# A change to a kernel

A Trainium2 kernel in raw Bass. Each change is traced through the code before it is run; then its result is given, and at the end why.

## The inputs

From the reference program:

~~~python
D_MODEL = 1024
BATCH = 1
SEQ = 1024
DEPTH = 1
HEAD_DIM = 64
N_Q_HEADS = D_MODEL // HEAD_DIM
N_KV_HEADS = N_Q_HEADS // 4
GQA_GROUP = N_Q_HEADS // N_KV_HEADS
ATTN_WIDTH = N_Q_HEADS * HEAD_DIM
KV_WIDTH = N_KV_HEADS * HEAD_DIM
WINDOW = 128
BLOCK = 128
CONV_WIDTH = D_MODEL
CONV_K = 3
D_FF = -(-8 * D_MODEL // (3 * 256)) * 256
SPLIT_SIZES = (ATTN_WIDTH, KV_WIDTH, KV_WIDTH, CONV_WIDTH, CONV_WIDTH, CONV_WIDTH, D_MODEL, D_MODEL)
IN_WIDTH = sum(SPLIT_SIZES)
SPLIT_POINTS = np.cumsum(SPLIT_SIZES)[:-1].tolist()
ALPHA = (2.0 * DEPTH) ** 0.25
BETA = (8.0 * DEPTH) ** -0.25
LN_EPS = 1e-5
NEG_INF = -1e30
kernel_name = "hybrid_shortconv_swa_sink_alibi_deepnorm"
_drawn_inputs = setup_inputs
def setup_inputs(seed: int = 0) -> dict:
    key = jax.random.key(seed)
    ks = jax.random.split(key, 13)
    f32 = jnp.float32
    x = jax.random.normal(ks[0], (BATCH, SEQ, D_MODEL), f32)
    w_in = jax.random.normal(ks[1], (DEPTH, D_MODEL, IN_WIDTH), f32) * D_MODEL ** -0.5
    conv_w = jax.random.normal(ks[2], (DEPTH, CONV_K, CONV_WIDTH), f32) * CONV_K ** -0.5
    attn_sinks = jax.random.normal(ks[3], (DEPTH, N_Q_HEADS), f32) * 0.5
    w_out = jax.random.normal(ks[4], (DEPTH, D_MODEL, D_MODEL), f32) * (D_MODEL ** -0.5 * BETA)
    ln1_g = 1.0 + 0.02 * jax.random.normal(ks[5], (DEPTH, D_MODEL), f32)
    ln1_b = 0.02 * jax.random.normal(ks[6], (DEPTH, D_MODEL), f32)
    w_gate = jax.random.normal(ks[7], (DEPTH, D_MODEL, D_FF), f32) * D_MODEL ** -0.5
    w_up = jax.random.normal(ks[8], (DEPTH, D_MODEL, D_FF), f32) * D_MODEL ** -0.5
    w_down = jax.random.normal(ks[9], (DEPTH, D_FF, D_MODEL), f32) * (D_FF ** -0.5 * BETA)
    ln2_g = 1.0 + 0.02 * jax.random.normal(ks[10], (DEPTH, D_MODEL), f32)
    ln2_b = 0.02 * jax.random.normal(ks[11], (DEPTH, D_MODEL), f32)
    return {"x": x, "w_in": w_in, "conv_w": conv_w, "attn_sinks": attn_sinks, "w_out": w_out,
            "ln1_g": ln1_g, "ln1_b": ln1_b, "w_gate": w_gate, "w_up": w_up, "w_down": w_down,
            "ln2_g": ln2_g, "ln2_b": ln2_b}
def setup_inputs(seed=0):
    import zlib
    import numpy as np
    out = dict(_drawn_inputs(seed))
    spreads = {}
    factors = {'attn_sinks': 7.906, 'ln2_g': 2.923, 'ln2_b': 2.83}
    for name, (base, spread) in spreads.items():
        noise = np.random.default_rng([zlib.crc32(name.encode()), seed]).standard_normal(out[name].shape)
        drawn = base * np.exp(spread * noise) if base else spread * noise
        out[name] = __import__('jax').numpy.asarray(drawn.astype(out[name].dtype))
    for name, factor in factors.items():
        out[name] = (out[name] * factor).astype(out[name].dtype)
    return out
~~~

## The kernel

This version passes the check below. Parts that the changes do not touch are left out, as marked.

~~~python
from contextlib import ExitStack
import numpy as np
import concourse.bass as bass
from concourse import mybir
F32 = mybir.dt.float32
F32R = mybir.dt.float32r
ALU = mybir.AluOpType
ACT = mybir.ActivationFunctionType
AX_X = mybir.AxisListType.X
P = 128
D = 1024
S = 1024
DT = D // P
HALF = 512
HD = 64
NQ, NKV = 16, 4
G = NQ // NKV
NB = S // P
DFF = 2816
FT = DFF // P
NG = FT // 2
ALPHA = 2.0 ** 0.25
EPS = 1e-5
NEG = -1e30
SCALE = HD ** -0.5
COL_Q, COL_K, COL_V = 0, D, D + NKV * HD
COL_CB = COL_V + NKV * HD
COL_CC, COL_CH, COL_GC, COL_GA = (COL_CB + D * n for n in (1, 2, 3, 4))
PRO_TILES = 4
TILES = [("q", 0), ("q", 1), ("ga", 0), ("ga", 1)] + [(x, j) for j in (0, 1) for x in ("cc", "ch", "gc", "cb")]
NT = len(TILES)
IN_TILES = PRO_TILES + NKV * NT
OUT_TILES = 2 * DT
COLS = {"q": COL_Q, "ga": COL_GA, "cc": COL_CC, "ch": COL_CH, "cb": COL_CB, "gc": COL_GC}
def head_schedule():
    first = 4
    steps = []
    for u in range(2 * NT):
        v = u - first
        if v >= 2 and v % 2 == 0 and (v - 2) // 2 < NB:
            steps.append(("scores", (v - 2) // 2))
        steps.append(("unit", u))
        if v >= 3 and v % 2 == 1 and (v - 3) // 2 < NB:
            steps.append(("turn", (v - 3) // 2))
        if v >= 4 and v % 2 == 0 and (v - 4) // 2 < NB:
            steps.append(("values", (v - 4) // 2))
    return steps
STEPS = head_schedule()
SOFT = 8
def turned(n, kb):
    return 0 if n == 0 else 2 * n - 1 + kb
NTURN = 2 * NB - 1
def build(nc, x, w_in, conv_w, sinks, w_out, ln1_g, ln1_b, w_gate, w_up, w_down, ln2_g, ln2_b, out):
    ctx = ExitStack()
    with ctx:
        def sem(name):
            return ctx.enter_context(nc.semaphore(name))
        def sb(stack, name, shape, dt=F32):
            return stack.enter_context(nc.sbuf_tensor(name, shape, dt))
        act_hi = sb(ctx, "act_hi", [P, DT, S], F32R)
        act_lo = sb(ctx, "act_lo", [P, DT, S], F32R)
        res = sb(ctx, "res", [P, DT, S])
        raw = sb(ctx, "raw", [P, 2, DT, P])
        w_hi = sb(ctx, "w_hi", [P, 2, DT, P], F32R)
        w_lo = sb(ctx, "w_lo", [P, 2, DT, P], F32R)
        ident = sb(ctx, "ident", [P, P])
        mean_of = sb(ctx, "mean_of", [P, P])
        cw = sb(ctx, "cw", [P, DT, 3])
        snk = sb(ctx, "snk", [P, NQ])
        lng = sb(ctx, "lng", [P, DT])
        lnb = sb(ctx, "lnb", [P, DT])
        std = sb(ctx, "std", [P, NB // 2])
        inv = sb(ctx, "inv", [P, NB // 2])
        eps = sb(ctx, "eps", [P, 1])
        with ExitStack() as st:
            q_st = sb(st, "q_st", [P, G, S], F32R)
            pt_hi = sb(st, "pt_hi", [P, 2, G * P], F32R)
            pt_lo = sb(st, "pt_lo", [P, 2, G * P], F32R)
            prob = sb(st, "prob", [P, G, 2 * P])
            ks_hi = sb(st, "ks_hi", [P, S], F32R)
            ks_lo = sb(st, "ks_lo", [P, S], F32R)
            vs = sb(st, "vs", [P, NB, 2 * HD], F32R)
            bias = sb(st, "bias", [P, G, 2 * P])
            negdist = sb(st, "negdist", [P, 2 * P])
            mask = sb(st, "mask", [P, 2 * P])
            ccs = sb(st, "ccs", [P, S])
            tga = sb(st, "tga", [P, 2, S])
# ... lines 88 to 108 left out
        ln2_rows = sb(late, "ln2_rows", [P, 2, D])
        sb(late, "spare", [P, HALF])
        raw_b = sb(late, "raw_b", [P, 2, DT, P])
# ... lines 112 to 114 left out
                m_hi.append(sb(st, f"m_hi{h}", [P, DT, HALF], F32R))
                m_lo.append(sb(st, f"m_lo{h}", [P, DT, HALF], F32R))
        with ExitStack() as st:
            w_hi_b = sb(st, "w_hi_b", [P, 2, DT, P], F32R)
            w_lo_b = sb(st, "w_lo_b", [P, 2, DT, P], F32R)
            wd_hi = sb(st, "wd_hi", [P, 2, D], F32R)
            wd_lo = sb(st, "wd_lo", [P, 2, D], F32R)
            raw_d = sb(st, "raw_d", [P, 2, D])
            hid_hi = sb(st, "hid_hi", [P, 2, S], F32R)
            hid_lo = sb(st, "hid_lo", [P, 2, S], F32R)
            tanh_g = sb(st, "tanh_g", [P, 2, HALF])
            hid = sb(st, "hid", [P, 2, HALF])
        with ExitStack() as st:
            ost = sb(st, "ost", [P, 4, D])
            bn = sb(st, "bn", [P, 2, 2, 6])
            mv = sb(st, "mv", [P, 2, 2])
            neg_mean = sb(st, "neg_mean", [P, 2])
            std2 = sb(st, "std2", [P, 2])
            inv2 = sb(st, "inv2", [P, 2])
        ps = ctx.enter_context(nc.psum_tensor("ps", [P, 8, HALF], F32))
        SCORE, TURN, OUT = 3, 5, 7
        scores_ps = ps[:, SCORE:SCORE + 2, :].rearrange("p b (g k) -> p (b g) k", k=2 * P)
        x_in = [sem(f"x_in{i}") for i in range(NB)]
        params_in = sem("params_in")
        w_in_s = [sem(f"w_landed{i}") for i in range(2)]
        tables = sem("tables")
        x_turned, x_hi_s, x_lo_s = sem("x_turned"), sem("x_hi_done"), sem("x_lo_done")
        w_hi_s, w_lo_s = sem("w_hi_done"), sem("w_lo_done")
        unit_s = sem("unit_done")
        k_copied, v_copied, v_turned, v_kept = sem("k_copied"), sem("v_copied"), sem("v_turned"), sem("v_kept")
        prep_act, prep_dve = sem("head_prep_act"), sem("head_prep_dve")
# ... lines 146 to 153 left out
        out_s, res_s = sem("out_unit_done"), sem("res_tile_done")
        acc_s, cen_s, sq_s = sem("channel_sum_step"), sem("centred"), sem("squared")
        even_s, odd_s, stat_s = sem("even_squares_step"), sem("odd_squares_step"), sem("stat_done")
        std_s, inv_s, norm_s = sem("std_done"), sem("inverse_done"), sem("normalised")
        n_hi_s, n_lo_s, scaled_s = sem("norm_hi_done"), sem("norm_lo_done"), sem("residual_scaled")
        fw_in = [sem(f"ffn_w_landed{i}") for i in range(6)]
        fw_hi_s, fw_lo_s = sem("ffn_w_hi_done"), sem("ffn_w_lo_done")
        f_s, d_s = sem("gate_up_unit_done"), sem("down_unit_done")
        silu_s, hid_s, add_s = sem("silu_act_step"), sem("hidden_step"), sem("down_added")
        rows_in = sem("ln2_rows_in")
        ot_s, bn_s, std2_s, inv2_s = sem("rows_turned"), sem("row_stats_step"), sem("row_std_done"), sem("row_inverse_done")
        rcen_s, rgam_s, rout_s = sem("rows_centred"), sem("rows_scaled"), sem("rows_done")
        stored = [sem(f"stored{i}") for i in range(4)]
        block = ctx.enter_context(nc.Block())
        def half(h):
            return slice(h * HALF, (h + 1) * HALF)
        def blk(n):
            return slice(n * P, (n + 1) * P)
        def fp(ap):
            return ap.bitcast(F32)
        def unit_bank(u):
            return u % 3
        def consumed(k, u):
            kind, j = TILES[u // 2]
            h = u % 2
            if kind == "q":
                return q_lo_s, 8 * k + 4 * j + 2 * h + 2
            if kind == "ga":
                return ga_s, 4 * k + 2 * j + h + 1
            if kind == "cc":
                return cc_s, 4 * k + 2 * j + h + 1
            if kind == "gc":
                return gc_s, 4 * k + 2 * j + h + 1
            return conv_s, 24 * k + 12 * j + (4 * h + 1 if kind == "ch" else 11 + h)
        def ffn_raw(s):
            return raw_b[:, s] if s < 2 else raw[:, s - 2] if s < 4 else raw_d[:, s - 4]
        def ffn_hi(s):
            return w_hi_b[:, s] if s < 2 else w_hi[:, s - 2] if s < 4 else wd_hi[:, s - 4]
        def ffn_lo(s):
            return w_lo_b[:, s] if s < 2 else w_lo[:, s - 2] if s < 4 else wd_lo[:, s - 4]
        def out_slot(v):
            return 4 + v % 2 if v in (10, 11, 14, 15) else 2 + v % 2
        def out_slot_free(v):
            return v - 1 if v < 10 else DT if v < 12 else v - 3
        def out_hi(v):
            hi = ffn_hi(out_slot(v))
            return hi if v not in (10, 11, 14, 15) else hi.rearrange("p (t c) -> p t c", c=P)
        def out_lo(v):
            lo = ffn_lo(out_slot(v))
            return lo if v not in (10, 11, 14, 15) else lo.rearrange("p (t c) -> p t c", c=P)
        OB = 4
        MEAN, VAR, INV = 6, 7, 5
        ROW_BANKS = [0, 2, 0, 2, 4, 6, 0, 2]
        def row_banks(i):
            return ps[:, ROW_BANKS[i]:ROW_BANKS[i] + 2, :]
        @block.sync
        def _(sp):
            def load_w(tile_slot, w, col):
                src = w[0, :, bass.ds(col, P)].rearrange("(t p) c -> p t c", p=P)
                sp.dma_start(raw[:, tile_slot], src).then_inc(w_in_s[tile_slot], 16)
            for i in range(4):
                sp.dma_start(xs[:, i, :], x[0, blk(i), :]).then_inc(x_in[i], 16)
            load_w(0, w_in, COL_K)
            for i in range(4, NB):
                sp.dma_start(xs[:, i, :], x[0, blk(i), :]).then_inc(x_in[i], 16)
            load_w(1, w_in, COL_K + P)
            with nc.allow_non_contiguous_dma(reason="per-channel parameters, loaded once"):
                sp.dma_start(snk[:], sinks[0:1, :].partition_broadcast(P)).then_inc(params_in, 16)
                for t in range(3):
                    sp.dma_start(cw[:, :, t], conv_w[0, t].rearrange("(m p) -> p m", p=P)).then_inc(params_in, 16)
                for dst, src in ((lng, ln1_g), (lnb, ln1_b)):
                    sp.dma_start(dst[:], src[0].rearrange("(m p) -> p m", p=P)).then_inc(params_in, 16)
            for t in (2, 3):
                sp.wait_ge(w_lo_s, t - 1)
                load_w(t % 2, w_in, COL_V + P * (t - 2))
            with sp.Fori(0, NKV) as k:
                for i, (kind, j) in enumerate(TILES):
                    sp.wait_ge(w_lo_s, k * NT + (PRO_TILES + i - 1))
                    load_w(i % 2, w_in, k * (2 * P) + (COLS[kind] + P * j))
            def load_ffn(g, s):
                if s < 4:
                    w = (w_gate, w_up)[s % 2]
                    src = w[0, :, bass.ds(g * (2 * P) + P * (s // 2), P)].rearrange("(t p) c -> p t c", p=P)
                else:
                    src = w_down[0, bass.ds(g * (2 * P) + P * (s - 4), P), :]
                sp.dma_start(ffn_raw(s), src).then_inc(fw_in[s], 16)
            for v in range(OUT_TILES):
                sp.wait_ge(w_lo_s, IN_TILES + v - 1)
                load_w(v % 2, w_out, P * (v % DT))
                if v == DT:
                    sp.wait_ge(merge_s, 2 * NKV)
                    load_ffn(0, 0)
                    load_ffn(0, 1)
            for s in (2, 3):
                sp.wait_ge(w_lo_s, IN_TILES + OUT_TILES - 3 + s)
                load_ffn(0, s)
            sp.wait_ge(out_s, OUT_TILES)
            load_ffn(0, 4)
            load_ffn(0, 5)
            with sp.Fori(1, NG) as g:
                for s in range(6):
                    sp.wait_ge(fw_lo_s, g * 6 + (s - 5))
                    load_ffn(g, s)
            sp.wait_ge(scaled_s, 2 * DT)
            for n, row in enumerate((ln2_g, ln2_b)):
                sp.dma_start(ln2_rows[:, n, :], row[0:1, :].partition_broadcast(P)).then_inc(rows_in, 16)
            for i in range(NB):
                sp.wait_ge(rout_s, i + 1)
                sp.dma_start(out[0, blk(i), :], ost[:, i % 4, :]).then_inc(stored[i % 4], 16)
            for i in range(4):
                sp.wait_ge(stored[i], 16 * NB // 4)
        @block.gpsimd
        def _(pool):
            pool.memset(ident[:], 0.0).then_inc(tables, 1)
            pool.wait_ge(tables, 1)
            pool.affine_select(out=ident[:], in_=ident[:], compare_op=ALU.not_equal, fill=1.0, base=0,
                               pattern=[[-1, P]], channel_multiplier=1).then_inc(tables, 1)
            pool.memset(mean_of[:], 1.0 / D).then_inc(tables, 1)
            pool.memset(eps[:], EPS).then_inc(tables, 1)
            pool.memset(u_pad[:, 0:2], 0.0).then_inc(tables, 1)
            pool.iota(negdist[:], pattern=[[1, 2 * P]], base=-P, channel_multiplier=-1,
                      allow_small_or_imprecise_dtypes=True).then_inc(tables, 1)
            pool.memset(mask[:], 0.0).then_inc(tables, 1)
            pool.wait_ge(tables, 7)
# ... lines 278 to 284 left out
            def low_part(count, slot):
                pool.wait_ge(w_hi_s, count)
                pool.tensor_tensor(w_lo[:, slot], raw[:, slot], fp(w_hi[:, slot]), ALU.subtract).then_inc(w_lo_s, 1)
            for t in range(6):
                low_part(t + 1, t % 2)
            def merge(k, h):
                pool.wait_ge(conv_s, k * 24 + (23 + h))
                pool.wait_ge(o_s, k * (3 * NB) + (3 * NB // 2) * (h + 1))
                both = res[:, bass.ds(k * 2, 2), half(h)]
                pool.tensor_tensor(both, both, tga[:, :, half(h)], ALU.add).then_inc(merge_s, 1)
            with pool.Fori(0, NKV) as k:
                for i in range(NT):
# ... lines 297 to 300 left out
            def ffn_low_part(g, s):
                pool.wait_ge(fw_hi_s, g * 6 + (s + 1))
                pool.tensor_tensor(ffn_lo(s), ffn_raw(s), fp(ffn_hi(s)), ALU.subtract).then_inc(fw_lo_s, 1)
            def channel_sum(q, m):
                if m == 0:
                    return
                pool.wait_ge(res_s, OB + DT * q + m + 1)
                first = res[:, 0, half(q)] if m == 1 else acc[:]
                if m == 1:
                    if q:
                        pool.wait_ge(stat_s, 1)
                else:
                    pool.wait_ge(acc_s, 7 * q + m - 1)
                pool.tensor_tensor(acc[:], first, res[:, m, half(q)], ALU.add).then_inc(acc_s, 1)
            def even_squares(q):
                for m in (2, 4, 6):
                    pool.wait_ge(sq_s, 8 * q + m + 1)
                    if m > 2:
                        pool.wait_ge(even_s, 3 * q + m // 2 - 1)
                    pool.tensor_tensor(sq_acc[:, 0], sq_acc[:, 0], sq[:, 0], ALU.add).then_inc(even_s, 1)
            def out_low_part(v):
                pool.wait_ge(w_hi_s, IN_TILES + v + 1)
                pool.tensor_tensor(out_lo(v), raw[:, v % 2], fp(out_hi(v)), ALU.subtract).then_inc(w_lo_s, 1)
# ... lines 324 to 340 left out
            ffn_low_part(0, 2)
            channel_sum(1, 6)
            ffn_low_part(0, 3)
            channel_sum(1, 7)
            even_squares(1)
            ffn_low_part(0, 4)
            ffn_low_part(0, 5)
            with pool.Fori(1, NG) as g:
                for s in range(6):
                    ffn_low_part(g, s)
            pool.wait_ge(rows_in, 32)
            for i in range(NB):
                pool.wait_ge(rgam_s, i + 1)
                pool.tensor_tensor(ost[:, i % 4, :], ost[:, i % 4, :], ln2_rows[:, 1, :], ALU.add).then_inc(rout_s, 1)
        @block.scalar
        def _(act):
            def high_part(landed, slot, free, count):
                act.wait_ge(w_in_s[slot], landed)
                if free is not None:
                    act.wait_ge(free, count)
                act.activation(w_hi[:, slot], raw[:, slot], ACT.Copy).then_inc(w_hi_s, 1)
            def x_high(i):
                act.wait_ge(x_turned, i + 1)
                st, cg = i // 2, i % 2
                act.activation(act_hi[:, 4 * cg:4 * cg + 4, blk(st)],
                               ps[:, 4 + i % 4, :].rearrange("p (c s) -> p c s", c=4), ACT.Copy).then_inc(x_hi_s, 1)
# ... lines 367 to 372 left out
            for n in range(2 * PRO_TILES):
# ... lines 374 to 376 left out
                if t < 2:
                    act.wait_ge(x_lo_s, 16)
                    for e in range(2):
                        for to in range(2):
                            act.activation(res[to * HD:(to + 1) * HD, 2 * (2 * t + e), half(h)],
                                           bank[e * HD:(e + 1) * HD, :], ACT.Copy).then_inc(k_copied, 1)
                else:
                    i = n - 4
                    if i >= 2:
                        act.wait_ge(v_turned, i - 1)
                    act.activation(yc[:, half(i % 2)], bank, ACT.Copy).then_inc(v_copied, 1)
                if h == 1:
                    high_part(16 * ((t + 2) // 2 + 1), t % 2, unit_s, n + 1)
            act.wait_ge(v_kept, 8)
            with act.Fori(0, NKV) as k:
                act.activation(ks_hi[:], res[:, bass.ds(k * 2, 1), :].rearrange("p a s -> p (a s)"), ACT.Copy).then_inc(prep_act, 1)
                act.activation(vs[:, :, 0:HD],
                               res[:, bass.ds(k * 2 + 1, 1), 0:NB * HD].rearrange("p a (b d) -> p (a b) d", b=NB),
# ... lines 395 to 443 left out
            def ffn_high_part(g, s, free, count):
                act.wait_ge(fw_in[s], (g + 1) * 16)
                act.wait_ge(free, count)
                act.activation(ffn_hi(s), ffn_raw(s), ACT.Copy).then_inc(fw_hi_s, 1)
            def squares(q, ms=range(DT)):
                for m in ms:
                    act.wait_ge(cen_s, 8 * q + m + 1)
                    if m >= 2 and 3 * q + (m - 2) // 2:
                        act.wait_ge((even_s, odd_s)[m % 2], 3 * q + (m - 2) // 2)
                    dst = sq_acc[:, m] if m < 2 else sq[:, m % 2]
                    act.activation(dst, res[:, m, half(q)], ACT.Square).then_inc(sq_s, 1)
            def root(q):
                act.wait_ge(stat_s, 3 * q + 2)
                act.activation(std[:], ps[:, VAR, 0:4], ACT.Sqrt, bias=eps[:]).then_inc(std_s, 1)
            def norm_high(q, ms):
                for m in ms:
                    act.wait_ge(norm_s, 8 * q + m + 1)
                    act.activation(act_hi[:, m, half(q)], res[:, m, half(q)], ACT.Identity,
                                   bias=lnb[:, m:m + 1]).then_inc(n_hi_s, 1)
            def out_high_part(v):
                act.wait_ge(w_in_s[v % 2], 16 * ((IN_TILES + v) // 2 + 1))
                act.wait_ge(out_s, out_slot_free(v))
                act.activation(out_hi(v), raw[:, v % 2], ACT.Copy).then_inc(w_hi_s, 1)
# ... lines 467 to 481 left out
            ffn_high_part(0, 3, out_s, 14)
            def silu(g, h, t):
                act.wait_ge(f_s, g * 8 + (4 * h + 2 * t + 1))
                if h:
                    act.wait_ge(hid_s, g * 12 + (3 * t + 1))
                act.activation(tanh_g[:, t], ps[:, 2 * t, :], ACT.Tanh, scale=0.5).then_inc(silu_s, 1)
                act.wait_ge(hid_s, g * 12 + (6 * h + 3 * t + 2))
                act.activation(hid_hi[:, t, half(h)], hid[:, t], ACT.Copy, scale=0.5).then_inc(silu_s, 1)
            squares(1)
            silu(0, 0, 0)
# ... lines 492 to 494 left out
            ffn_high_part(0, 4, out_s, OUT_TILES)
            ffn_high_part(0, 5, out_s, OUT_TILES)
            with act.Fori(0, NG - 1) as g:
                silu(g, 1, 0)
                silu(g, 1, 1)
                for s in range(4):
                    ffn_high_part(g + 1, s, f_s, g * 8 + 8)
                for s in (4, 5):
                    ffn_high_part(g + 1, s, d_s, g * 16 + 16)
                act.wait_ge(hid_s, g * 12 + 12)
                silu(g + 1, 0, 0)
                silu(g + 1, 0, 1)
            silu(NG - 1, 1, 0)
            silu(NG - 1, 1, 1)
            def row_centre(i):
                act.wait_ge(bn_s, 4 * i + 3)
                act.activation(std2[:, i % 2:i % 2 + 1], mv[:, i % 2, 1:2], ACT.Sqrt, bias=eps[:]).then_inc(std2_s, 1)
                act.wait_ge(bn_s, 4 * i + 4)
                if i >= 4:
                    act.wait_ge(stored[i % 4], 16 * (i // 4))
                act.activation(ost[:, i % 4, :].rearrange("p (b s) -> p b s", b=2), row_banks(i), ACT.Identity,
                               bias=neg_mean[:, i % 2:i % 2 + 1]).then_inc(rcen_s, 1)
            for i in range(NB):
                row_centre(i)
        @block.vector
        def _(dve):
            dve.wait_ge(tables, 13)
            for i in range(16):
                dve.wait_ge(x_hi_s, i + 1)
                st, cg = i // 2, i % 2
                dst = (slice(None), slice(4 * cg, 4 * cg + 4), blk(st))
                dve.tensor_tensor(act_lo[dst], ps[:, 4 + i % 4, :].rearrange("p (c s) -> p c s", c=4),
                                  fp(act_hi[dst]), ALU.subtract).then_inc(x_lo_s, 1)
            for i in range(4):
                j, h = i // 2, i % 2
                dve.wait_ge(v_turned, i + 1)
# ... lines 531 to 535 left out
            with dve.Fori(0, NKV) as k:
                def prep_done(n):
                    dve.wait_ge(prep_dve, k * 9 + n)
# ... lines 539 to 545 left out
                for g in range(G):
                    dve.scalar_tensor_tensor(out=bias[:, g], in0=negdist[:], scalar=slope[:, g:g + 1], in1=mask[:],
                                             op0=ALU.mult, op1=ALU.add).then_inc(prep_dve, 1)
                prep_done(6)
                dve.tensor_scalar(slope[:], slope[:], 2.0 ** (-8.0 * G / NQ), None, ALU.mult).then_inc(prep_dve, 1)
                dve.tensor_copy(snkc[:], snk[:, bass.ds(k * G, G)]).then_inc(prep_dve, 1)
                dve.tensor_copy(cwc[:], cw[:, bass.ds(k * 2, 2), :]).then_inc(prep_dve, 1)
                prep_done(9)
                def conv_done(j, n):
                    if 12 * j + n:
                        dve.wait_ge(conv_s, k * 24 + (12 * j + n))
                def unit(n):
                    kind, j = TILES[n // 2]
                    h = n % 2
# ... lines 560 to 592 left out
                def soft_done(n, step):
                    if SOFT * n + step:
                        dve.wait_ge(soft_s, k * (SOFT * NB) + (SOFT * n + step))
# ... lines 596 to 608 left out
                def normalise(n):
                    lo = P if n == 0 else 0
                    dve.wait_ge(exp_s, k * (5 * NB) + (5 * n + 5))
                    dve.tensor_tensor(rden[:], rsum[:], sink_e[:], ALU.add).then_inc(soft_s, 1)
                    soft_done(n, 6)
                    dve.reciprocal(rden[:], rden[:]).then_inc(soft_s, 1)
                    soft_done(n, 7)
                    dve.tensor_tensor(prob[:, :, lo:], prob[:, :, lo:],
                                      rden[:].rearrange("p (g o) -> p g o", o=1).broadcast_to([P, G, 2 * P - lo]),
                                      ALU.mult).then_inc(soft_s, 1)
                def gate_attention(n):
                    def o_done(i):
                        if 3 * n + i:
                            dve.wait_ge(o_s, k * (3 * NB) + (3 * n + i))
# ... lines 623 to 648 left out
            def mixer_low(h, m):
                dve.wait_ge(m_hi_s, DT * h + m + 1)
                dve.scalar_tensor_tensor(out=m_lo[h][:, m], in0=res[:, m, half(h)], scalar=0.5,
                                         in1=fp(m_hi[h][:, m]), op0=ALU.mult, op1=ALU.subtract).then_inc(m_lo_s, 1)
            def x_sum(h, m):
                dve.wait_ge(m_lo_s, DT * h + m + 1)
                dve.tensor_tensor(res[:, m, half(h)], fp(act_hi[:, m, half(h)]), fp(act_lo[:, m, half(h)]),
                                  ALU.add).then_inc(xsum_s, 1)
            def centre(q):
                def odd_squares(m):
                    dve.wait_ge(sq_s, 8 * q + m + 1)
                    if m > 3:
                        dve.wait_ge(odd_s, 3 * q + m // 2 - 1)
                    dve.tensor_tensor(sq_acc[:, 1], sq_acc[:, 1], sq[:, 1], ALU.add).then_inc(odd_s, 1)
# ... lines 663 to 670 left out
            def invert(q):
                dve.wait_ge(std_s, q + 1)
                dve.reciprocal(inv[:], std[:]).then_inc(inv_s, 1)
            def norm_low(q, m):
                dve.wait_ge(n_hi_s, 8 * q + m + 1)
                dve.scalar_tensor_tensor(out=act_lo[:, m, half(q)], in0=res[:, m, half(q)], scalar=lnb[:, m:m + 1],
                                         in1=fp(act_hi[:, m, half(q)]), op0=ALU.add,
                                         op1=ALU.subtract).then_inc(n_lo_s, 1)
            def normalise_half(q, ms):
                dve.wait_ge(stat_s, 3 * q + 3)
                dve.wait_ge(sq_s, 8 * q + 8)
                for m in ms:
                    tile = res[:, m, half(q)]
                    dve.scalar_tensor_tensor(out=tile, in0=tile, scalar=lng[:, m:m + 1], in1=ps[:, INV, :],
                                             op0=ALU.mult, op1=ALU.mult).then_inc(norm_s, 1)
                    if m > ms[0]:
                        norm_low(q, m - 1)
                norm_low(q, ms[-1])
            def scale_residual(q):
                dve.wait_ge(n_lo_s, 8 * q + 8)
                for m in range(DT):
                    dve.tensor_scalar(res[:, m, half(q)], res[:, m, half(q)], lnb[:, m:m + 1], ALPHA,
                                      ALU.add, ALU.mult).then_inc(scaled_s, 1)
# ... lines 694 to 696 left out
            for v in range(OUT_TILES):
# ... lines 698 to 702 left out
                dve.scalar_tensor_tensor(out=res[:, m, half(h)], in0=res[:, m, half(h)], scalar=ALPHA,
                                         in1=ps[:, v % OB, :], op0=ALU.mult, op1=ALU.add).then_inc(res_s, 1)
                if h == 0:
                    mixer_low(1, m)
# ... lines 707 to 714 left out
                if v == DT + 6:
                    scale_residual(0)
            def hidden(g, h, t):
                dve.wait_ge(silu_s, g * 8 + (4 * h + 2 * t + 1))
                if h:
                    dve.wait_ge(hid_s, g * 12 + (3 * t + 3))
                dve.scalar_tensor_tensor(out=hid[:, t], in0=tanh_g[:, t], scalar=1.0, in1=ps[:, 2 * t, :],
                                         op0=ALU.add, op1=ALU.mult).then_inc(hid_s, 1)
                dve.wait_ge(f_s, g * 8 + (4 * h + 2 * t + 2))
                dve.wait_ge(hid_s, g * 12 + (6 * h + 3 * t + 1))
                dve.tensor_tensor(hid[:, t], hid[:, t], ps[:, 2 * t + 1, :], ALU.mult).then_inc(hid_s, 1)
                dve.wait_ge(silu_s, g * 8 + (4 * h + 2 * t + 2))
                dve.scalar_tensor_tensor(out=hid_lo[:, t, half(h)], in0=hid[:, t], scalar=0.5,
                                         in1=fp(hid_hi[:, t, half(h)]), op0=ALU.mult,
                                         op1=ALU.subtract).then_inc(hid_s, 1)
            dve.wait_ge(res_s, OB + OUT_TILES)
            centre(1)
# ... lines 732 to 736 left out
            dve.wait_ge(scaled_s, 2 * DT)
            def add_down(g, v):
                h, m = v // DT, v % DT
                dve.wait_ge(d_s, g * 16 + (v + 1))
                dve.tensor_tensor(res[:, m, half(h)], res[:, m, half(h)], ps[:, 4 + v % 4, :],
                                  ALU.add).then_inc(add_s, 1)
            with dve.Fori(0, NG - 1) as g:
                hidden(g, 1, 0)
                hidden(g, 1, 1)
                for v in range(2 * DT):
                    add_down(g, v)
                dve.wait_ge(add_s, g * 16 + 16)
                dve.wait_ge(hid_s, g * 12 + 12)
                hidden(g + 1, 0, 0)
                hidden(g + 1, 0, 1)
            hidden(NG - 1, 1, 0)
            hidden(NG - 1, 1, 1)
            def row_stats(i):
                k = i % 2
                dve.wait_ge(ot_s, i + 1)
                for b in range(2):
                    dve.bn_stats(bn[:, k, b], row_banks(i)[:, b]).then_inc(bn_s, 1)
                dve.wait_ge(bn_s, 4 * i + 2)
                dve.bn_aggr(mv[:, k], bn[:, k].rearrange("p b s -> p (b s)")).then_inc(bn_s, 1)
                dve.wait_ge(bn_s, 4 * i + 3)
                dve.tensor_scalar(neg_mean[:, k:k + 1], mv[:, k, 0:1], -1.0, None, ALU.mult).then_inc(bn_s, 1)
            def row_scale(i):
                k = i % 2
                dve.wait_ge(std2_s, i + 1)
                dve.reciprocal(inv2[:, k:k + 1], std2[:, k:k + 1]).then_inc(inv2_s, 1)
                dve.wait_ge(rcen_s, i + 1)
                dve.wait_ge(inv2_s, i + 1)
                dve.scalar_tensor_tensor(out=ost[:, i % 4, :], in0=ost[:, i % 4, :], scalar=inv2[:, k:k + 1],
                                         in1=ln2_rows[:, 0, :], op0=ALU.mult, op1=ALU.mult).then_inc(rgam_s, 1)
            dve.wait_ge(rows_in, 32)
            for v in range(DT + 1):
                add_down(NG - 1, v)
            add_down(NG - 1, 9)
            row_stats(0)
            add_down(NG - 1, 10)
            add_down(NG - 1, 11)
            row_stats(1)
            row_scale(0)
            for v in range(12, 14):
                add_down(NG - 1, v)
            row_scale(1)
            for v in range(14, 16):
                add_down(NG - 1, v)
            for i in range(2, NB):
                row_stats(i)
                if i > 2:
                    row_scale(i - 1)
            row_scale(NB - 1)
        @block.tensor
        def _(pe):
            def product(bank, w_h, w_l, a_hi, a_lo, tiles, ready=None):
                for t in range(tiles):
                    if ready is not None:
                        ready(t)
                    pe.matmul(bank, w_h(t), a_hi(t), start=(t == 0), stop=False)
                    pe.matmul(bank, w_h(t), a_lo(t), start=False, stop=False)
                    last = pe.matmul(bank, w_l(t), a_hi(t), start=False, stop=(t == tiles - 1))
                return last
            def project(slot, h, bank, ready=None):
                return product(ps[:, bank, :], lambda t: w_hi[:, slot, t], lambda t: w_lo[:, slot, t],
                               lambda t: act_hi[:, t, half(h)], lambda t: act_lo[:, t, half(h)], DT, ready)
            pe.wait_ge(tables, 2)
            def turn_x(i):
                st, cg = i // 2, i % 2
                pe.wait_ge(x_in[st], 16)
                if i >= 4:
                    pe.wait_ge(x_lo_s, i - 3)
                for c in range(4):
                    last = pe.transpose(ps[:, 4 + i % 4, blk(c)], xs[:, st, blk(4 * cg + c)], ident[:])
                last.then_inc(x_turned, 1)
            def turn_v(i):
                pe.wait_ge(v_copied, i + 1)
                if i >= 2:
                    pe.wait_ge(v_kept, 2 * (i - 1))
                for b in range(4):
                    last = pe.transpose(ps[:, 3 + i % 2, blk(b)], yc[:, (i % 2) * HALF + b * P:(i % 2) * HALF + (b + 1) * P],
                                        ident[:])
                last.then_inc(v_turned, 1)
            for i in range(8):
                turn_x(i)
# ... lines 822 to 882 left out
            def mean(q):
                pe.wait_ge(acc_s, 7 * (q + 1))
                pe.matmul(ps[:, MEAN, :], mean_of[:], acc[:], start=True, stop=True).then_inc(stat_s, 1)
            def variance(q):
                pe.wait_ge(even_s, 3 * (q + 1))
                pe.wait_ge(odd_s, 3 * (q + 1))
                for b in range(4):
                    for part in range(2):
                        last = pe.matmul(ps[:, VAR, b:b + 1], sq_acc[:, part, blk(b)], mean_of[:, 0:1],
                                         start=(part == 0), stop=(part == 1))
                last.then_inc(stat_s, 1)
            def spread(q):
                pe.wait_ge(inv_s, q + 1)
                for b in range(4):
                    last = pe.matmul(ps[:, INV, blk(b)], inv[:, b:b + 1].broadcast_to([P, P]), ident[:],
                                     start=True, stop=True)
                last.then_inc(stat_s, 1)
            def weave(at, ready=None):
                def hook(t):
                    if ready is not None:
                        ready(t)
                    if t in at:
                        at[t]()
                return hook
            def project_out(h, v, w, bank, at={}):
                pe.wait_ge(w_lo_s, v + (IN_TILES + 1))
                pe.wait_ge(res_s, v + 1)
                return product(ps[:, bank, :], lambda t: out_hi(w)[:, t], lambda t: out_lo(w)[:, t],
                               lambda t: m_hi[h][:, t], lambda t: m_lo[h][:, t], DT,
                               weave(at, lambda t: pe.wait_ge(m_lo_s, DT * h + t + 1))).then_inc(out_s, 1)
            with pe.Fori(0, DT // OB) as i:
                for e in range(OB):
                    project_out(0, i * OB + e, e, e)
            for v in range(DT, 2 * DT):
                project_out(1, v, v, v % OB, {DT + 1: {0: lambda: mean(0)}, DT + 3: {4: lambda: variance(0)},
                                              DT + 4: {2: lambda: spread(0)}}.get(v, {}))
            def gate_up(g, h, s, ready=None):
                if h == 0:
                    pe.wait_ge(fw_lo_s, g * 6 + (s + 1))
                w_h, w_l = ffn_hi(s), ffn_lo(s)
                product(ps[:, s, :], lambda t: w_h[:, t], lambda t: w_l[:, t],
                        lambda t: act_hi[:, t, half(h)], lambda t: act_lo[:, t, half(h)], DT,
                        ready).then_inc(f_s, 1)
            def down(g, h, m):
                v = h * DT + m
                if m == 0:
                    pe.wait_ge(fw_lo_s, g * 6 + 6)
                    pe.wait_ge(hid_s, g * 12 + 6 * (h + 1))
                if v >= 4:
                    pe.wait_ge(add_s, g * 16 + (v - 3))
                product(ps[:, 4 + v % 4, :], lambda t: wd_hi[:, t, blk(m)], lambda t: wd_lo[:, t, blk(m)],
                        lambda t: hid_hi[:, t, half(h)], lambda t: hid_lo[:, t, half(h)], 2).then_inc(d_s, 1)
            head_hooks = {0: {4: lambda: mean(1)}, 2: {1: lambda: variance(1), 5: lambda: spread(1)}}
            for s in range(4):
                pe.wait_ge(res_s, OUT_TILES + s + 1)
                gate_up(0, 0, s, weave(head_hooks.get(s, {}),
                                       (lambda t: pe.wait_ge(n_lo_s, t + 1)) if s == 0 else None))
            def second_half(g):
                for s in range(4):
                    pe.wait_ge(hid_s, g * 12 + (3 * (s // 2) + 1 + s % 2))
                    gate_up(g, 1, s, (lambda t: pe.wait_ge(n_lo_s, DT + t + 1)) if s == 0 else None)
            with pe.Fori(0, NG - 1) as g:
                second_half(g)
                for h in range(2):
                    for m in range(DT):
                        down(g, h, m)
                for s in range(4):
                    pe.wait_ge(hid_s, g * 12 + (6 + 3 * (s // 2) + 1 + s % 2))
                    gate_up(g + 1, 0, s)
                pe.wait_ge(add_s, g * 16 + 2 * DT)
            second_half(NG - 1)
            for m in range(DT):
                down(NG - 1, 0, m)
            def turn_rows(i):
                pe.wait_ge(add_s, 16 * (NG - 1) + DT * (i // 4 + 1))
                if i >= 2:
                    pe.wait_ge(rcen_s, max(j for j in range(i) if ROW_BANKS[j] == ROW_BANKS[i]) + 1
                               if ROW_BANKS[i] in ROW_BANKS[:i] else 1)
                for c in range(DT):
                    last = pe.transpose(row_banks(i)[:, c // 4, blk(c % 4)], res[:, c, blk(i)], ident[:])
                last.then_inc(ot_s, 1)
            for m in range(DT):
                down(NG - 1, 1, m)
                if m in (1, 2):
                    turn_rows(m - 1)
            for i in range(2, NB):
                turn_rows(i)
_INS = ["x", "w_in", "conv_w", "attn_sinks", "w_out", "ln1_g", "ln1_b", "w_gate", "w_up", "w_down", "ln2_g", "ln2_b"]
def kernel(**inputs):
    import concourse.bacc as bacc
    from concourse.bass_utils import run_bass_kernel_spmd
    nc = bacc.Bacc("TRN2", target_bir_lowering=False, num_devices=1)
    arrays, args = {}, []
    for name in _INS:
        a = np.ascontiguousarray(inputs[name])
        arrays[f"in_{name}"] = a
        args.append(nc.dram_tensor(f"in_{name}", a.shape, mybir.dt.from_np(a.dtype), kind="ExternalInput").ap())
    out = nc.dram_tensor("out", (1, S, D), F32, kind="ExternalOutput").ap()
    build(nc, *args, out)
    r = run_bass_kernel_spmd(nc, [arrays], core_ids=[0])
    return r.results[0]["out"]
~~~

## The check

Each version is built for the chip and then run in the instruction-level simulator with its race detector on. The run must end, and the outputs must be finite and agree with the reference within bounds. A version can fail by a data race, a semaphore race, a deadlock, NaN or inf, wrong values, a read of memory that it has not written, or a refusal by the build. The simulator fills memory that was never written with NaN and refuses most reads of bytes that still belong to an earlier tile.

## Change 1, to the kernel above

~~~diff
--- before.py
+++ after.py
@@ -46,6 +46,8 @@
             steps.append(("values", (v - 4) // 2))
     return steps
 STEPS = head_schedule()
+LAST = [("unit", 0), ("rows", 0), ("unit", 1), ("silu", 0), ("rows", 1), ("unit", 2), ("rows", 2), ("unit", 3),
+        ("silu", 1)] + [("rows", i) for i in range(3, NB)]
 SOFT = 8
 def turned(n, kb):
     return 0 if n == 0 else 2 * n - 1 + kb
@@ -163,6 +165,7 @@
         rows_in = sem("ln2_rows_in")
         ot_s, bn_s, std2_s, inv2_s = sem("rows_turned"), sem("row_stats_step"), sem("row_std_done"), sem("row_inverse_done")
         rcen_s, rgam_s, rout_s = sem("rows_centred"), sem("rows_scaled"), sem("rows_done")
+        last_s = sem("last_half_row_done")
         stored = [sem(f"stored{i}") for i in range(4)]
         block = ctx.enter_context(nc.Block())
         def half(h):
@@ -203,7 +206,7 @@
             return lo if v not in (10, 11, 14, 15) else lo.rearrange("p (t c) -> p t c", c=P)
         OB = 4
         MEAN, VAR, INV = 6, 7, 5
-        ROW_BANKS = [0, 2, 0, 2, 4, 6, 0, 2]
+        ROW_BANKS = [4, 6, 4, 6, 0, 2, 4, 6]
         def row_banks(i):
             return ps[:, ROW_BANKS[i]:ROW_BANKS[i] + 2, :]
         @block.sync
@@ -257,11 +260,15 @@
             sp.wait_ge(scaled_s, 2 * DT)
             for n, row in enumerate((ln2_g, ln2_b)):
                 sp.dma_start(ln2_rows[:, n, :], row[0:1, :].partition_broadcast(P)).then_inc(rows_in, 16)
-            for i in range(NB):
+            for i in range(NB - 1):
                 sp.wait_ge(rout_s, i + 1)
                 sp.dma_start(out[0, blk(i), :], ost[:, i % 4, :]).then_inc(stored[i % 4], 16)
+            i = NB - 1
+            for b, half_done in enumerate((rout_s, last_s)):
+                sp.wait_ge(half_done, NB if b == 0 else 1)
+                sp.dma_start(out[0, blk(i), half(b)], ost[:, i % 4, half(b)]).then_inc(stored[i % 4], 16)
             for i in range(4):
-                sp.wait_ge(stored[i], 16 * NB // 4)
+                sp.wait_ge(stored[i], 16 * (NB // 4 + (i == 3)))
         @block.gpsimd
         def _(pool):
             pool.memset(ident[:], 0.0).then_inc(tables, 1)
@@ -350,8 +357,10 @@
                     ffn_low_part(g, s)
             pool.wait_ge(rows_in, 32)
             for i in range(NB):
+                cols = slice(0, HALF if i == NB - 1 else D)
                 pool.wait_ge(rgam_s, i + 1)
-                pool.tensor_tensor(ost[:, i % 4, :], ost[:, i % 4, :], ln2_rows[:, 1, :], ALU.add).then_inc(rout_s, 1)
+                pool.tensor_tensor(ost[:, i % 4, cols], ost[:, i % 4, cols], ln2_rows[:, 1, cols],
+                                   ALU.add).then_inc(rout_s, 1)
         @block.scalar
         def _(act):
             def high_part(landed, slot, free, count):
@@ -504,18 +513,22 @@
                 act.wait_ge(hid_s, g * 12 + 12)
                 silu(g + 1, 0, 0)
                 silu(g + 1, 0, 1)
-            silu(NG - 1, 1, 0)
-            silu(NG - 1, 1, 1)
             def row_centre(i):
                 act.wait_ge(bn_s, 4 * i + 3)
                 act.activation(std2[:, i % 2:i % 2 + 1], mv[:, i % 2, 1:2], ACT.Sqrt, bias=eps[:]).then_inc(std2_s, 1)
                 act.wait_ge(bn_s, 4 * i + 4)
                 if i >= 4:
                     act.wait_ge(stored[i % 4], 16 * (i // 4))
-                act.activation(ost[:, i % 4, :].rearrange("p (b s) -> p b s", b=2), row_banks(i), ACT.Identity,
-                               bias=neg_mean[:, i % 2:i % 2 + 1]).then_inc(rcen_s, 1)
-            for i in range(NB):
-                row_centre(i)
+                for bs in ((0, 2),) if i < NB - 1 else ((0, 1), (1, 2)):
+                    cols = slice(bs[0] * HALF, bs[1] * HALF)
+                    act.activation(ost[:, i % 4, cols].rearrange("p (b s) -> p b s", s=HALF),
+                                   row_banks(i)[:, bs[0]:bs[1]], ACT.Identity,
+                                   bias=neg_mean[:, i % 2:i % 2 + 1]).then_inc(rcen_s, 1)
+            for step, n in LAST:
+                if step == "silu":
+                    silu(NG - 1, 1, n)
+                elif step == "rows":
+                    row_centre(n)
         @block.vector
         def _(dve):
             dve.wait_ge(tables, 13)
@@ -749,12 +762,10 @@
                 dve.wait_ge(hid_s, g * 12 + 12)
                 hidden(g + 1, 0, 0)
                 hidden(g + 1, 0, 1)
-            hidden(NG - 1, 1, 0)
-            hidden(NG - 1, 1, 1)
             def row_stats(i):
                 k = i % 2
-                dve.wait_ge(ot_s, i + 1)
                 for b in range(2):
+                    dve.wait_ge(ot_s, 2 * i + b + 1)
                     dve.bn_stats(bn[:, k, b], row_banks(i)[:, b]).then_inc(bn_s, 1)
                 dve.wait_ge(bn_s, 4 * i + 2)
                 dve.bn_aggr(mv[:, k], bn[:, k].rearrange("p b s -> p (b s)")).then_inc(bn_s, 1)
@@ -764,29 +775,23 @@
                 k = i % 2
                 dve.wait_ge(std2_s, i + 1)
                 dve.reciprocal(inv2[:, k:k + 1], std2[:, k:k + 1]).then_inc(inv2_s, 1)
-                dve.wait_ge(rcen_s, i + 1)
                 dve.wait_ge(inv2_s, i + 1)
-                dve.scalar_tensor_tensor(out=ost[:, i % 4, :], in0=ost[:, i % 4, :], scalar=inv2[:, k:k + 1],
-                                         in1=ln2_rows[:, 0, :], op0=ALU.mult, op1=ALU.mult).then_inc(rgam_s, 1)
+                for b in range(1 if i < NB - 1 else 2):
+                    cols = slice(0, D) if i < NB - 1 else half(b)
+                    dve.wait_ge(rcen_s, i + b + 1)
+                    dve.scalar_tensor_tensor(out=ost[:, i % 4, cols], in0=ost[:, i % 4, cols],
+                                             scalar=inv2[:, k:k + 1], in1=ln2_rows[:, 0, cols], op0=ALU.mult,
+                                             op1=ALU.mult).then_inc(rgam_s, 1)
             dve.wait_ge(rows_in, 32)
-            for v in range(DT + 1):
-                add_down(NG - 1, v)
-            add_down(NG - 1, 9)
-            row_stats(0)
-            add_down(NG - 1, 10)
-            add_down(NG - 1, 11)
-            row_stats(1)
-            row_scale(0)
-            for v in range(12, 14):
-                add_down(NG - 1, v)
-            row_scale(1)
-            for v in range(14, 16):
-                add_down(NG - 1, v)
-            for i in range(2, NB):
-                row_stats(i)
-                if i > 2:
-                    row_scale(i - 1)
-            row_scale(NB - 1)
+            for step, n in LAST:
+                if step == "silu":
+                    hidden(NG - 1, 1, n)
+                elif step == "rows":
+                    row_stats(n)
+                    row_scale(n)
+            last = ost[:, (NB - 1) % 4, half(1)]
+            dve.wait_ge(rgam_s, NB + 1)
+            dve.tensor_tensor(last, last, ln2_rows[:, 1, half(1)], ALU.add).then_inc(last_s, 1)
         @block.tensor
         def _(pe):
             def product(bank, w_h, w_l, a_hi, a_lo, tiles, ready=None):
@@ -937,12 +942,12 @@
                 pe.wait_ge(res_s, OUT_TILES + s + 1)
                 gate_up(0, 0, s, weave(head_hooks.get(s, {}),
                                        (lambda t: pe.wait_ge(n_lo_s, t + 1)) if s == 0 else None))
-            def second_half(g):
+            def second_half(g, s):
+                pe.wait_ge(hid_s, g * 12 + (3 * (s // 2) + 1 + s % 2))
+                gate_up(g, 1, s, (lambda t: pe.wait_ge(n_lo_s, DT + t + 1)) if s == 0 else None)
+            with pe.Fori(0, NG - 1) as g:
                 for s in range(4):
-                    pe.wait_ge(hid_s, g * 12 + (3 * (s // 2) + 1 + s % 2))
-                    gate_up(g, 1, s, (lambda t: pe.wait_ge(n_lo_s, DT + t + 1)) if s == 0 else None)
-            with pe.Fori(0, NG - 1) as g:
-                second_half(g)
+                    second_half(g, s)
                 for h in range(2):
                     for m in range(DT):
                         down(g, h, m)
@@ -950,23 +955,28 @@
                     pe.wait_ge(hid_s, g * 12 + (6 + 3 * (s // 2) + 1 + s % 2))
                     gate_up(g + 1, 0, s)
                 pe.wait_ge(add_s, g * 16 + 2 * DT)
-            second_half(NG - 1)
-            for m in range(DT):
-                down(NG - 1, 0, m)
-            def turn_rows(i):
-                pe.wait_ge(add_s, 16 * (NG - 1) + DT * (i // 4 + 1))
-                if i >= 2:
-                    pe.wait_ge(rcen_s, max(j for j in range(i) if ROW_BANKS[j] == ROW_BANKS[i]) + 1
-                               if ROW_BANKS[i] in ROW_BANKS[:i] else 1)
-                for c in range(DT):
-                    last = pe.transpose(row_banks(i)[:, c // 4, blk(c % 4)], res[:, c, blk(i)], ident[:])
-                last.then_inc(ot_s, 1)
-            for m in range(DT):
-                down(NG - 1, 1, m)
-                if m in (1, 2):
-                    turn_rows(m - 1)
-            for i in range(2, NB):
-                turn_rows(i)
+            def last_rows(i):
+                g = NG - 1
+                pe.wait_ge(hid_s, g * 12 + 6 * (i // 4 + 1))
+                if i == 0:
+                    pe.wait_ge(fw_lo_s, g * 6 + 6)
+                if ROW_BANKS[i] in ROW_BANKS[:i]:
+                    pe.wait_ge(rcen_s, max(j for j in range(i) if ROW_BANKS[j] == ROW_BANKS[i]) + 1)
+                for b in range(2):
+                    bank = row_banks(i)[:, b]
+                    for c in range(4):
+                        pe.matmul(bank[:, blk(c)], res[:, 4 * b + c, blk(i)], ident[:], is_transpose=True,
+                                  start=(c == 0), stop=False)
+                    for t in range(2):
+                        pe.matmul(bank, hid_hi[:, t, blk(i)], wd_hi[:, t, half(b)], start=False, stop=False)
+                        pe.matmul(bank, hid_hi[:, t, blk(i)], wd_lo[:, t, half(b)], start=False, stop=False)
+                        last = pe.matmul(bank, hid_lo[:, t, blk(i)], wd_hi[:, t, half(b)], start=False, stop=(t == 1))
+                    last.then_inc(ot_s, 1)
+            for step, n in LAST:
+                if step == "unit":
+                    second_half(NG - 1, n)
+                elif step == "rows":
+                    last_rows(n)
 _INS = ["x", "w_in", "conv_w", "attn_sinks", "w_out", "ln1_g", "ln1_b", "w_gate", "w_up", "w_down", "ln2_g", "ln2_b"]
 def kernel(**inputs):
     import concourse.bacc as bacc
~~~

### Trace

1. The diff in order.
 - `LAST` interleaves gate/up units, silu halves and output rows for the last group. `last_s` is new.
 - `ROW_BANKS` becomes `[4, 6, 4, 6, 0, 2, 4, 6]`.
 - sync: row 7 is stored in two halves, and the final wait on `stored[3]` is one increment higher.
 - gpsimd: row 7 adds only columns 0:512.
 - scalar: `row_centre` splits row 7, and `silu` moves into `LAST`.
 - vector: `row_stats` waits on `ot_s` per bank, `row_scale` splits row 7, `add_down` of the last group goes, and a final half-row add increments `last_s`.
 - tensor: `second_half` takes one unit. `down(NG-1, ...)` and `turn_rows` are replaced by `last_rows`, which puts residual transposes and the down product into one bank.

2. Does the PSUM accumulation in `last_rows` give res plus down? The transpose at c=0 has `start=True`, which clears the bank's bits. c=1..3 have `start=False` and meet clear bits, so they overwrite their 128 columns. `res` and `ident` are F32, and the Trainium skill's PSUM page says that an fp32 transpose does set the written bits, unlike a 2-byte one. The following matmuls therefore add. Shapes: `hid_hi[:, t, blk(i)]` is 128x128, `wd_hi[:, t, half(b)]` is 128x512, and the output is one 2 KiB bank. The first matmul operand is stationary, so the result is [rows, channels]. That is the intended sum.

3. Is `res` complete for groups 0..9? The loop ends each trip with `pe.wait_ge(add_s, g * 16 + 2 * DT)`, which at g=9 is 160. All earlier additions have landed, and the last group needs no `add_down`. This closes.

4. Banks. Unit s writes bank s after `hid_s` reaches 120 + 1, 2, 4, 5, each being the vector step that last read that bank. Rows 0 and 1 take banks 4-5 and 6-7, last read by `add_down` at g=9 and covered by the 160 wait. Row 2 waits `rcen_s` 1, row 3 waits 2, row 6 waits 3, row 7 waits 4. Rows 4 and 5 take banks 0-1 and 2-3 with no `rcen_s` wait, but `hid_s >= 132` means every last-group read of banks 0-3 is over. `rcen_s` for a row follows `bn_s` 4i+4, so both readers are done. Vector reads the row's bank 0 while PE fills its bank 1, which is a different bank. No collision here.

5. Do the three queues block one another? PE unit 0 gives `f_s` 85. Row 0 needs `hid_s` 126, given by `hidden(10,0,0)` and `hidden(10,0,1)` in the last loop trip. Unit 1 gives `f_s` 86. Scalar runs `row_centre(0)`, then `silu` 0 on `f_s` 85; vector runs row 0, then `hidden` 0 on 85 and 86. Row 2 on PE needs `rcen_s` 1, already reachable. Unit 3 gives `f_s` 88 before silu 1, and row 4 needs `hid_s` 132 after it. No cycle appears.

6. Counts. `ot_s` rises by 2 per row, and the waits are 2i+b+1, so row 7 waits 15 and 16. `rcen_s` ends at 9: row 7 waits 8 and 9. `rgam_s` ends at 9: gpsimd waits 8, the final vector add waits 9. `rout_s` reaches 8. `stored[3]` gets 16 from row 3 and 32 from row 7, matching 16 * 3 = 48. The two row-7 halves touch disjoint columns. These agree.

7. Which bytes does the row phase own? The FFN tensors are in one `with ExitStack() as st`, and `ost`, `bn`, `mv` and the rest are in the next, opened after the first is released. They therefore start from the same base. Per partition: `w_hi_b` is 2*8*128*4 = 8192 bytes at 0, `w_lo_b` 8192 at 8192, `wd_hi` 8192 at 16384. `ost` is 4*1024*4 = 16384 bytes at 0, so `bn` (96 bytes) starts at 16384, on `wd_hi[:, 0, 0:24]`, and `mv`, `neg_mean`, `std2` and `inv2` follow within the same first columns.

8. Is `ost` safe over the gate and up weights? `ost[:, 0]` lies on `w_hi_b[:, 0]`, used by unit 0, which PE issues before row 0. `ost[:, 1]` lies on `w_hi_b[:, 1]`, used by unit 1, before row 1. `ost[:, 2]` and `ost[:, 3]` lie on the low parts of units 0 and 1. PE matmuls complete in program order, so `ot_s` for the row implies that the unit has read its weights. The `LAST` order protects `ost`.

9. Is `bn` safe over `wd_hi`? In the passing code `row_stats(0)` followed `add_down(NG - 1, 9)`, hence `d_s` for v=9. The last product reading `wd_hi[:, t, blk(0)]` was `down(NG - 1, 1, 0)`, v=8. The later products read columns from 128 upward, so the small tensors at columns near 0 to 56 were free. The removed `add_down` waits carried that order.

10. Now row 0: vector waits `ot_s >= 1` and runs `dve.bn_stats(bn[:, k, b], ...)` with k=0, b=0, writing 24 bytes at 16384, which is `wd_hi[:, 0, 0:6]`. PE proceeds through bank 1 of row 0 (columns 512:1024, no overlap), unit 1, and then row 1, whose b=0 matmuls read `wd_hi[:, 0, half(0)]`, columns 0:512. Before that read PE waits for `hid_s` 126 and, in unit 1, `hid_s` 122, both already met. Row 1 has no `rcen_s` wait, since bank 6 is new. Nothing waits on `bn_s`. The write and the read of the same bytes are unordered in both directions.

11. Could a later wait rescue the data? Row 2 waits `rcen_s >= 1`, which follows `bn_stats` of row 0. That only guarantees that the statistics have already replaced the weights, so row 2's first columns would be wrong even under an ordered schedule. `row_stats(1)` writes `bn[:, 1]` at 16432, also in `wd_hi[:, 0]`, against row 2's reads. No reload of `wd_hi` follows group 10.

12. Weighing. The allocations of the two stacks are printed in full, so the overlap rests on the second stack reusing the released base, which the careful ordering of `ost` after units 0 and 1 fits. Bank use, counts and queue order hold. The first fault is vector's `bn_stats` write for row 0 against PE's read of `wd_hi` in row 1, with no semaphore between. On a chip wrong values would follow from the same overlap; in the check the race is met first. Forecast: a data race in SBUF.

Verdict before the run: it fails with a data race (chance of passing: 6 in 100).

### Result

The version failed with a data race.

~~~text
RaceCondition: Single-core race (core 0)
READ(wd_hi) without proper synchronization with prior op WRITE(bn) which is DVE instruction #1008, but this READ is only synchronized with DVE instructions through #1007.
Prior Instruction I-2302 : DVE BNStats wait:S[rows_turned]>=1 out=[dt.float32@bn_set:[[24, 128], [1, 6]]] in=[dt.float32@ps_set+2048:[[4096, 128], [1, 512]]]  update:S[row_stats_step]++1
Current Instruction I-4757 :  PE Matmult out=[dt.float32@ps_set+3072:[[4096, 128], [1, 512]]] in=[dt.float32r@wd_hi_set:[[2048, 128], [1, 512]], dt.float32r@hid_hi_set+128:[[2048, 128], [1, 128]]] start_tensor_calc=False stop_tensor_calc=False tile_size=(128, 128) tile_position=(0, 0) 
~~~

## Trying a fix

Step 10 found it: I-2302 writes `bn` for row 0 over `wd_hi`, which I-4757 reads for row 1 (bank 6, +3072). Step 11 shows that waiting cannot save those weights. All the small row tensors need bytes outside both weights; 16384 bytes of padding reach `raw_d`.

~~~diff
--- before.py
+++ after.py
@@ -129,4 +129,5 @@
         with ExitStack() as st:
             ost = sb(st, "ost", [P, 4, D])
+            sb(st, "row_pad", [P, 4, D])
             bn = sb(st, "bn", [P, 2, 2, 6])
             mv = sb(st, "mv", [P, 2, 2])
~~~

The padding moves `bn` to byte 32768, the start of `raw_d`, past `wd_hi` and `wd_lo`. Row 0 waits for `fw_lo_s` 66, so `ot_s` follows every use of `raw_d`. All five small tensors end far below `hid_hi` at 40960, and the stack stays shorter than the FFN one. The waits and counts stay as they were. The risk left is a fault later in the new row schedule, or in mixing transposes with accumulation. Chance of passing: 88 in 100.

The patched version passed the check.

The pass confirms that moving the small tensors by 16384 bytes removes the reported race and that no second fault stood behind it in the check; the patched version was not run on a chip. This cures the fault: no wait is added and every part of the change stays. It gives up 16384 bytes per partition in the row stack, within the span of the FFN stack. No other printed place needs mending. On waiting, the try says more than step 11 shows: step 11 takes only PE waiting for vector. The other order, `row_stats(0)` behind the last read of `wd_hi`, would deadlock, because row 2 on PE waits for `rcen_s` 1, which follows those statistics.

## Why change 1 failed

Tensors of a released scope can share bytes with tensors allocated later, so a write to those bytes on one engine needs a semaphore path from the last read of the old tensor on another. The layout and message show this. Before, `add_down(NG - 1, 9)` and `ot_s` both held `row_stats(0)` behind the last read of `wd_hi[:, 0, 0:128]`. After the change every row reads those columns, and the first `bn_stats` waits only for row 0's first bank, so the reads of rows 1 to 7 are not covered. A chip would be harmed: by the Trainium skill's architecture page engines synchronise only through semaphores, and row 2 would multiply by statistics (not run).

The trace in hindsight. Step 10 decided it, on the layout of step 7, whose reuse of the released base was inferred and is confirmed by the message. Recounting gives `add_s` 160, `rcen_s` waits 1, 2, 3 and 4 for the reused banks, `ot_s` waits 15 and 16 for row 7, and 48 on `stored[3]`, all as written. Step 9 is incomplete in crediting the order to the removed `add_down` waits: the old `ot_s` wait carried it too, since `turn_rows(0)` followed v=9 on PE. In step 10, "Nothing waits on `bn_s`" is false as written: PE, the reader, does not, but vector's own `row_stats` and scalar's `row_centre` do, and the latter is how step 11's `rcen_s` follows the statistics. The patched version keeps the transposes and products in one bank, the bank order and the row-7 counts, so its pass agrees with steps 2, 4, 5 and 6 as a whole without testing any of them alone. Step 11's wrong values come from the same overlap, which the patched version does not have.

To carry over. When a change removes waits, or reads a buffer later or over more of its columns, list every tensor that shares its bytes through a released allocation scope, small statistics tensors included, and find what puts each write after the last read of the old tensor; between two engines that is a semaphore path.
